# Start-up of the first input projection: queue of the first gain load and order of the first tile's matmuls

A Trainium2 kernel in raw Bass, reviewed for correctness before it was run.

## The reference

~~~python
import jax, jax.numpy as jnp
from jax import lax
import numpy as np
D_MODEL = 1024
BATCH = 1
SEQ = 512
DEPTH = 2
CHUNK = 64
EPS = 1e-6
D_RNN = 1536
RNN_BLOCKS = 16
BLOCK_W = D_RNN // RNN_BLOCKS
CONV_WIDTH = 4
LRU_C = 8.0
HEAD_DIM = 64
N_Q_HEADS = D_MODEL // HEAD_DIM
N_KV_HEADS = 2
GROUP = N_Q_HEADS // N_KV_HEADS
WINDOW = 128
WINDOW_CHUNKS = WINDOW // CHUNK
KEYS_PER_BLOCK = WINDOW_CHUNKS * CHUNK
NEG_INF = -1e30
D_FF = ((8 * D_MODEL // 3 + 255) // 256) * 256
kernel_name = "yoco_rglru_swa_sink_alibi_sandwich"
def rmsnorm(x, g):
    xf = x.astype(jnp.float32)
    y = xf * lax.rsqrt(jnp.mean(xf * xf, axis=-1, keepdims=True) + EPS)
    return (y * g.astype(jnp.float32)).astype(x.dtype)
def swiglu(h, w_gu, w_down):
    u = h @ w_gu
    return (jax.nn.silu(u[..., :D_FF]) * u[..., D_FF:]) @ w_down
def rglru_mixer(h, w_in, conv_w, conv_b, w_rg, b_rg, w_ig, b_ig, lam, w_out):
    B, S, _ = h.shape
    u = h @ w_in
    gate_br, x_br = u[..., :D_RNN], u[..., D_RNN:]
    xp = jnp.pad(x_br, ((0, 0), (CONV_WIDTH - 1, 0), (0, 0)))
    xc = conv_b + xp[:, 0:S, :] * conv_w[0]
    for k in range(1, CONV_WIDTH):
        xc = xc + xp[:, k:k + S, :] * conv_w[k]
    xb = xc.reshape(B, S, RNN_BLOCKS, BLOCK_W)
    r = jax.nn.sigmoid(jnp.einsum('bsnc,ncd->bsnd', xb, w_rg) + b_rg).reshape(B, S, D_RNN)
    i = jax.nn.sigmoid(jnp.einsum('bsnc,ncd->bsnd', xb, w_ig) + b_ig).reshape(B, S, D_RNN)
    log_a = -LRU_C * r.astype(jnp.float32) * jax.nn.softplus(-lam.astype(jnp.float32))
    a = jnp.exp(log_a)
    b = jnp.sqrt(-jnp.expm1(2.0 * log_a)) * (i * xc).astype(jnp.float32)
    def step(carry, ab):
        at, bt = ab
        carry = at * carry + bt
        return carry, carry
    _, hs = lax.scan(step, jnp.zeros((B, D_RNN), jnp.float32),
                     (jnp.swapaxes(a, 0, 1), jnp.swapaxes(b, 0, 1)))
    y = jnp.swapaxes(hs, 0, 1).astype(h.dtype) * jax.nn.gelu(gate_br)
    return y @ w_out
def window_blocks(t, nc):
    tp = jnp.pad(t, ((0, 0), (WINDOW_CHUNKS - 1, 0), (0, 0), (0, 0), (0, 0)))
    return jnp.concatenate([tp[:, j:j + nc] for j in range(WINDOW_CHUNKS)], axis=2)
def swa_sink_attention(hn, w_q, sinks, w_o, k, v):
    B, S, _ = hn.shape
    nc = S // CHUNK
    q = (hn @ w_q).reshape(B, nc, CHUNK, N_KV_HEADS, GROUP, HEAD_DIM)
    kw = window_blocks(k.reshape(B, nc, CHUNK, N_KV_HEADS, HEAD_DIM), nc)
    vw = window_blocks(v.reshape(B, nc, CHUNK, N_KV_HEADS, HEAD_DIM), nc)
    s = jnp.einsum('bcqkgd,bcwkd->bckgqw', q, kw).astype(jnp.float32) * (HEAD_DIM ** -0.5)
    rel = (jnp.arange(CHUNK)[:, None] - jnp.arange(KEYS_PER_BLOCK)[None, :]
           + (WINDOW_CHUNKS - 1) * CHUNK)
    dist = jnp.abs(rel).astype(jnp.float32)
    slopes = jnp.exp2(-8.0 * jnp.arange(1, N_Q_HEADS + 1, dtype=jnp.float32) / N_Q_HEADS)
    alibi = -slopes.reshape(N_KV_HEADS, GROUP)[:, :, None, None] * dist
    key_chunk = (jnp.arange(nc)[:, None] - (WINDOW_CHUNKS - 1)
                 + (jnp.arange(KEYS_PER_BLOCK) // CHUNK)[None, :])
    valid = (key_chunk >= 0)[None, :, None, None, None, :]
    s = jnp.where(valid, s + alibi[None, None], NEG_INF)
    sink = sinks.astype(jnp.float32).reshape(N_KV_HEADS, GROUP)[None, None, :, :, None, None]
    m = jnp.maximum(jnp.max(s, axis=-1, keepdims=True), sink)
    p = jnp.exp(s - m)
    p = p / (jnp.sum(p, axis=-1, keepdims=True) + jnp.exp(sink - m))
    o = jnp.einsum('bckgqw,bcwkd->bcqkgd', p.astype(vw.dtype), vw)
    return o.reshape(B, S, N_Q_HEADS * HEAD_DIM) @ w_o
def setup_inputs(seed: int = 0) -> dict:
    key = jax.random.key(seed)
    ks = jax.random.split(key, 24)
    n_a = DEPTH // 2
    n_b = DEPTH - n_a
    f32 = jnp.float32
    nrm = lambda k, shape, fan: jax.random.normal(k, shape, f32) * fan ** -0.5
    gain = lambda k, shape: 1.0 + 0.05 * jax.random.normal(k, shape, f32)
    a0 = jax.random.uniform(ks[9], (n_a, D_RNN), f32, 0.9, 0.999)
    sig = a0 ** (1.0 / LRU_C)
    return {
        "x": jax.random.normal(ks[0], (BATCH, SEQ, D_MODEL), f32),
        "a_w_in": nrm(ks[1], (n_a, D_MODEL, 2 * D_RNN), D_MODEL),
        "a_conv_w": nrm(ks[2], (n_a, CONV_WIDTH, D_RNN), CONV_WIDTH),
        "a_conv_b": 0.01 * jax.random.normal(ks[3], (n_a, D_RNN), f32),
        "a_w_rg": nrm(ks[4], (n_a, RNN_BLOCKS, BLOCK_W, BLOCK_W), BLOCK_W),
        "a_b_rg": 0.01 * jax.random.normal(ks[5], (n_a, RNN_BLOCKS, BLOCK_W), f32),
        "a_w_ig": nrm(ks[6], (n_a, RNN_BLOCKS, BLOCK_W, BLOCK_W), BLOCK_W),
        "a_b_ig": 0.01 * jax.random.normal(ks[7], (n_a, RNN_BLOCKS, BLOCK_W), f32),
        "a_lam": jnp.log(sig / (1.0 - sig)),
        "a_w_out": nrm(ks[8], (n_a, D_RNN, D_MODEL), D_RNN),
        "kv_norm": gain(ks[10], (D_MODEL,)),
        "w_kv": nrm(ks[11], (D_MODEL, 2 * N_KV_HEADS * HEAD_DIM), D_MODEL),
        "b_w_q": nrm(ks[12], (n_b, D_MODEL, N_Q_HEADS * HEAD_DIM), D_MODEL),
        "b_sinks": jax.random.normal(ks[13], (n_b, N_Q_HEADS), f32),
        "b_w_o": nrm(ks[14], (n_b, N_Q_HEADS * HEAD_DIM, D_MODEL), N_Q_HEADS * HEAD_DIM),
        "ffn_w_gu": nrm(ks[15], (DEPTH, D_MODEL, 2 * D_FF), D_MODEL),
        "ffn_w_down": nrm(ks[16], (DEPTH, D_FF, D_MODEL), D_FF),
        "mix_pre": gain(ks[17], (DEPTH, D_MODEL)),
        "mix_post": gain(ks[18], (DEPTH, D_MODEL)),
        "ffn_pre": gain(ks[19], (DEPTH, D_MODEL)),
        "ffn_post": gain(ks[20], (DEPTH, D_MODEL)),
    }
def reference(x, a_w_in, a_conv_w, a_conv_b, a_w_rg, a_b_rg, a_w_ig, a_b_ig, a_lam, a_w_out,
              kv_norm, w_kv, b_w_q, b_sinks, b_w_o, ffn_w_gu, ffn_w_down,
              mix_pre, mix_post, ffn_pre, ffn_post):
    B, S, _ = x.shape
    n_a = DEPTH // 2
    h = x
    k = v = None
    for l in range(DEPTH):
        hn = rmsnorm(h, mix_pre[l])
        if l < n_a:
            mix = rglru_mixer(hn, a_w_in[l], a_conv_w[l], a_conv_b[l], a_w_rg[l], a_b_rg[l],
                              a_w_ig[l], a_b_ig[l], a_lam[l], a_w_out[l])
        else:
            if l == n_a:
                kv = rmsnorm(h, kv_norm) @ w_kv
                k = kv[..., :N_KV_HEADS * HEAD_DIM].reshape(B, S, N_KV_HEADS, HEAD_DIM)
                v = kv[..., N_KV_HEADS * HEAD_DIM:].reshape(B, S, N_KV_HEADS, HEAD_DIM)
            j = l - n_a
            mix = swa_sink_attention(hn, b_w_q[j], b_sinks[j], b_w_o[j], k, v)
        h = h + rmsnorm(mix, mix_post[l])
        f = swiglu(rmsnorm(h, ffn_pre[l]), ffn_w_gu[l], ffn_w_down[l])
        h = h + rmsnorm(f, ffn_post[l])
    return h
_drawn_inputs = setup_inputs
def setup_inputs(seed=0):
    import zlib
    import numpy as np
    out = dict(_drawn_inputs(seed))
    spreads = {}
    factors = {'a_b_rg': 23.658, 'a_b_ig': 8.0}
    for name, (base, spread) in spreads.items():
        noise = np.random.default_rng([zlib.crc32(name.encode()), seed]).standard_normal(out[name].shape)
        drawn = base * np.exp(spread * noise) if base else spread * noise
        out[name] = __import__('jax').numpy.asarray(drawn.astype(out[name].dtype))
    for name, factor in factors.items():
        out[name] = (out[name] * factor).astype(out[name].dtype)
    return out
~~~

## The kernel before

This version passed the check below.

Parts that the change does not touch are left out, as marked.

~~~python
import concourse.bass as bass
from concourse import mybir
from contextlib import ExitStack
F32 = mybir.dt.float32
F32R = mybir.dt.float32r
BF16 = mybir.dt.bfloat16
I32 = mybir.dt.int32
ALU = mybir.AluOpType
ACT = mybir.ActivationFunctionType
AX = mybir.AxisListType
P = 128
D, S, R, FF = 1024, 512, 1536, 2816
DC, RC, FC = D // P, R // P, FF // P
TC = S // P
BW = 96
HD, HEADS, CHUNK = 64, 16, 64
EPS = 1e-6
MASKED = 1e33
W_COLS = 1024
T_IN = 0
T_OUT = T_IN + 32
T_GU = [T_OUT + RC, 0]
T_DN = [T_GU[0] + 2 * FC, 0]
T_KV = T_DN[0] + FC
T_K, T_V = T_KV, T_KV + 2
T_Q = T_KV + 2
Q_TILE = [T_KV + 1, T_KV + 3] + [T_Q + m for m in range(2, DC)]
T_O = T_Q + DC
T_GU[1] = T_O + DC
T_DN[1] = T_GU[1] + 2 * FC
T_END = T_DN[1] + FC
LAST_K = 4
RI_AT = [0, 256, 640 - 128]
RI_COLS = 896
R_TILE, I_TILE = 6, 7
R_CONV_W, R_CONV_B, R_BRG, R_BIG, R_LAM, R_KV, R_Q, R_ROWS = 0, 48, 60, 72, 84, 96, 104, 112
START_PARTS = [(0, 0, 4), (0, 4, 8), (1, 0, 4), (1, 4, 8), (2, 0, 8), (3, 0, 8)]
PLAIN = 3
SEVEN = FC - PLAIN
HS, HW = S // 2, W_COLS // 2
HID_RING = 8
OWN_LOADS = {10: 6, 13: 7, 17: 2, 18: 3, 19: 4, 20: 5}
OWN_ORDER = [6, 7, 2, 3, 4, 5]
AT_T3, AT_T2, AT_T4, AT_T1 = 0, 1, 2, 3
T_ORDER = [AT_T3, AT_T1, AT_T2, AT_T4]
T_LOW_ORDER = [AT_T3, AT_T2, AT_T4, AT_T1]
PAIRS_H = HEADS // 2
WIN = 3 * CHUNK
Q_BANK = [1, 3] + [2] * 6
# ... lines 50 to 88 left out
def trunk(nc, x, a_w_in, a_conv_w, a_conv_b, a_w_rg, a_b_rg, a_w_ig, a_b_ig, a_lam, a_w_out,
# ... lines 90 to 129 left out
    U = at["top"]
# ... lines 131 to 195 left out
    with ExitStack() as ctx:
        ps = ctx.enter_context(nc.psum_tensor("ps", [P, 8, S], F32))
# ... lines 198 to 217 left out
        def sem(name):
            return ctx.enter_context(nc.semaphore(name))
        x_landed = [sem(f"x_landed{c}") for c in range(TC)]
        gain_landed = sem("gain_landed")
        post_landed = sem("post_landed")
        pre_landed = sem("pre_landed")
# ... lines 224 to 238 left out
        raw_scaled = sem("raw_scaled")
        w_hi_ready = sem("w_hi_ready")
        w_lo_ready = sem("w_lo_ready")
        tiles_done = sem("tiles_done")
        acc_ready = sem("acc_ready")
# ... lines 244 to 284 left out
        first_turned = sem("first_turned")
        first_hi = sem("first_hi")
        first_lo = sem("first_lo")
        last_acc = sem("last_acc")
        last_sq = sem("last_sq")
# ... lines 290 to 338 left out
        block = ctx.enter_context(nc.Block())
        @block.sync
        def _(sp):
            def raw_free(t):
                last = raw_before(t)
                if last < 0:
                    return
                if pair_of_seven(last) is not None:
                    f, c = pair_of_seven(last)
                    sp.wait_ge(s4_ready, SEVEN * f + c + 1)
                else:
                    sp.wait_ge(w_lo_ready, upto(last))
            def chunks(t, src):
                raw_free(t)
                dst = raw[:, t % 4, :].rearrange("p (k n) -> p k n", n=P)
                sp.dma_start(dst, src).then_inc(raw_landed[t % 4], 16)
            def rows(t, src):
                raw_free(t)
                sp.dma_start(raw[:, t % 4, :], src).then_inc(raw_landed[t % 4], 16)
            def load_in(t):
                g, p = t // 8, t % 8
                half, m = (1, 3 * g + p) if p < 3 else (0, 3 * g + p - 3)
                chunks(t, win_v[:, :, half, m, :])
            def load_gates(t):
                g, which = t // 8, t % 8 - R_TILE
                if g == 0:
                    sp.wait_ge(zero_ready, 1)
                else:
                    sp.wait_ge(w_lo_ready, t - 8 + 1)
                for b, r0, n, k, p0 in ri_parts:
                    lo = RI_AT[k] + BW * b
                    sp.dma_start(ri_raw[p0:p0 + n, which, lo:lo + BW], rg_v[which][r0:r0 + n, b, g, :])\
                        .then_inc(ri_landed[which], 16)
            def load_gains(b):
                if b == 0:
                    sp.wait_ge(w_lo_ready, T_OUT)
                else:
                    sp.wait_ge(h_ready, TC * b)
                sp.dma_start(gpost[:, :], gain_post[b].broadcast_to([P, D])).then_inc(post_landed, 16)
                if b == 0 or b == 2:
                    if b == 2:
                        sp.wait_ge(hn_ready, TC)
                    sp.dma_start(gpre[:, :], gain_pre[b].broadcast_to([P, D])).then_inc(pre_landed, 16)
            def load_x(c):
                sp.dma_start(h[:, c, :], x[0, c * P:(c + 1) * P, :]).then_inc(x_landed[c], 16)
            sp.dma_start(gain_row[:, :], mix_pre[0:1, :]).then_inc(gain_landed, 16)
            load_x(0)
            load_x(1)
            load_in(0)
            load_x(2)
            load_x(3)
            for t in range(1, 4):
                load_in(t)
            sp.dma_start(r_rows[0:48, :], a_conv_w[0].rearrange("w (c p) -> (w c) p", p=P)).then_inc(params_landed, 16)
            for row, v in ((R_CONV_B, a_conv_b[0]), (R_BRG, a_b_rg[0].rearrange("n c -> (n c)")),
                           (R_BIG, a_b_ig[0].rearrange("n c -> (n c)")), (R_LAM, a_lam[0])):
                sp.dma_start(r_rows[row:row + 12, :], v.rearrange("(c p) -> c p", p=P)).then_inc(params_landed, 16)
            for row, v in ((R_KV, kv_norm), (R_Q, mix_pre[1])):
                sp.dma_start(r_rows[row:row + 8, :], v.rearrange("(c p) -> c p", p=P)).then_inc(params_landed, 16)
            sp.dma_start(sinks_in[:, :], b_sinks[0:1, :].broadcast_to([P, HEADS])).then_inc(params_landed, 16)
            for t in range(4, T_OUT):
                if is_gate_tile(t):
                    load_gates(t)
                else:
                    load_in(t)
            for k in range(RC):
                rows(T_OUT + k, wout_v[k])
                if k == 4:
                    load_gains(0)
            def load_ffn(f):
                for p in range(2 * FC):
                    chunks(T_GU[f] + p, gu_v[f][:, :, p % 2, p // 2, :])
                    if p == 10:
                        load_gains(2 * f + 1)
                for k in range(FC):
                    rows(T_DN[f] + k, dn_v[f][k])
                    if f == 0 and k in OWN_LOADS:
                        load_own_queries(OWN_LOADS[k])
            def load_queries(m):
                t = Q_TILE[m]
                raw_free(t)
                for g in range(2):
                    dst = raw_of(t).rearrange("p (k n) -> p k n", n=P)[:, :, HD * g:HD * g + HD]
                    sp.dma_start(dst, q_v[:, :, g, m, :]).then_inc(raw_landed[t % 4], 16)
            def load_own_queries(m):
                if m < 6:
                    sp.wait_ge(hidlo_ready, 2 * HID_RING)
                else:
                    sp.wait_ge(hid_ready, FC)
                i = own_raw(Q_TILE[m])
                for g in range(2):
                    dst = raw_of(Q_TILE[m]).rearrange("p (k n) -> p k n", n=P)[:, :, HD * g:HD * g + HD]
                    sp.dma_start(dst, q_v[:, :, g, m, :]).then_inc(own_landed[i], 16)
            load_ffn(0)
            chunks(T_K, kv_v[:, :, 0, :])
# ... lines 434 to 436 left out
            for m in range(DC):
                t = T_O + m
                raw_free(t)
                for g in range(2):
                    sp.dma_start(raw[HD * g:HD * g + HD, t % 4, :], o_v[g, m, :, :]).then_inc(raw_landed[t % 4], 16)
                if m == 0:
                    load_gains(2)
            load_ffn(1)
            for t in range(TC - 1):
                sp.wait_ge(h_ready, 3 * TC + t + 1)
                sp.dma_start(out[0, t * P:(t + 1) * P, :], h[:, t, :]).then_inc(out_stored, 16)
            for half in range(2):
                sp.wait_ge(h_ready, 4 * TC + half)
                cols = slice(half * S, half * S + S)
                sp.dma_start(out[0, S - P:S, cols], h[:, TC - 1, cols]).then_inc(out_stored, 16)
            sp.wait_ge(out_stored, 16 * (TC + 1))
        @block.gpsimd
        def _(pool):
# ... lines 455 to 465 left out
            nc.gpsimd.iota(dist_i[:, :], pattern=[[-1, WIN]], base=CHUNK, channel_multiplier=1)\
                .then_inc(consts_ready, 1)
            pool.wait_ge(w_hi_ready, 1)
            nc.gpsimd.tensor_tensor(w_lo[:, 0, :], raw[:, 0, :], w_hi[:, 0, :].bitcast(F32), ALU.subtract)\
                .then_inc(w_lo_ready, 1)
            def scale_rows(t):
                if own_raw(t) is None:
# ... lines 473 to 478 left out
                nc.gpsimd.tensor_tensor(tile, tile, gains, ALU.mult).then_inc(raw_scaled, 1)
            for m in OWN_ORDER:
                scale_rows(Q_TILE[m])
            for t in range(T_KV, T_Q + 2):
                scale_rows(t)
            pool.wait_ge(tiles_done, upto(T_DN[0] + FC - 1))
            nc.gpsimd.memset(v_diag[:, :, :, :], 0.0)
            nc.gpsimd.memset(k_hi[:, 0:CHUNK].bitcast(F32), 0.0)
            nc.gpsimd.memset(k_lo[:, 0:CHUNK].bitcast(F32), 0.0).then_inc(kpad_ready, 1)
        @block.scalar
        def _(act):
            def split_hi(t):
                if t >= T_END:
                    return
                if is_gate_tile(t):
                    which = t % 8 - R_TILE
                    act.wait_ge(ri_landed[which], 96 * (t // 8 + 1))
                elif T_KV <= t < T_O:
                    act.wait_ge(raw_scaled, scaled_index(t) + 1)
                else:
                    act.wait_ge(raw_landed[t % 4], raw_count(t))
                if early_place(t) is not None:
                    if t < T_KV:
                        act.wait_ge(ylo_ready, RC)
                    elif t < T_GU[1]:
                        act.wait_ge(hidlo_ready, HID_RING)
                    else:
                        act.wait_ge(o_ready, PAIRS_H)
                elif t >= 4 and pair_of_seven(t - 4) is not None:
                    f = pair_of_seven(t - 4)[0]
                    act.wait_ge([p2_done, p6_done, p3_done, p5_done][t % 4], SEVEN * (f + 1))
                elif t >= 4:
                    act.wait_ge(tiles_done, upto(t - 4))
                if is_gate_tile(t):
                    nc.scalar.copy(w_hi[:, t % 4, 0:RI_COLS], ri_raw[:, t % 8 - R_TILE, :]).then_inc(w_hi_ready, 1)
                else:
                    nc.scalar.copy(halves(t)[0], raw_of(t)).then_inc(w_hi_ready, 1)
            def root_mean_square(n, src):
                nc.scalar.activation(junk[:, :], src, ACT.Square, scale=D ** -0.5, accum_out=ss[:, n:n + 1])\
                    .then_inc(sq_ready, 1)
                act.wait_ge(sq_ready, n + 1)
                nc.scalar.activation(std[:, n:n + 1], ss[:, n:n + 1], ACT.Sqrt, bias=eps[:, 0:1]).then_inc(std_ready, 1)
            def x_high(b, t):
                act.wait_ge(turned, TC * b + t + 1)
                nc.scalar.copy(x_hi[:, :, t * P:(t + 1) * P], turned_in(t)).then_inc(xhi_ready, 1)
            act.wait_ge(eps_ready, 1)
            nc.scalar.activation(std[:, 32:33], eps[:, 0:1], ACT.Sqrt)
            def square_x(t):
                act.wait_ge(x_landed[t], 16)
                if t == 0:
                    act.wait_ge(ident_ready, 1)
                root_mean_square(pre_at(-1, t), h[:, t, :])
            def first_high(i):
                t, k0, k1 = START_PARTS[i]
                act.wait_ge(first_turned, i + 1)
                nc.scalar.copy(x_hi[:, k0:k1, t * P:(t + 1) * P], turned_in(t)[:, k0:k1, :]).then_inc(first_hi, 1)
            square_x(0)
            square_x(1)
            split_hi(0)
            for i in range(4):
                first_high(i)
            square_x(2)
            split_hi(1)
            square_x(3)
            first_high(4)
            split_hi(2)
            first_high(5)
            act.wait_ge(lam_abs, 1)
            nc.scalar.activation(sp_t[:, 1, :], sp_t[:, 0, :], ACT.Exp, scale=-1.0).then_inc(lam_exp, 1)
            def tanh_i(g):
                for j in range(3):
                    c = 3 * g + j
                    act.wait_ge(tiles_done, 8 * g + I_TILE + 1)
                    if g > 0:
                        act.wait_ge(ylo_ready, c - 2)
                    nc.scalar.activation(t_i[:, j, :], bank((12 * g + 9 + j) % 8), ACT.Tanh,
                                         bias=half_b[:, RC + c:RC + c + 1], scale=0.5).then_inc(ti_ready, 1)
            def tanh_r(g):
                for j in range(3):
                    c = 3 * g + j
                    if c == 0:
                        act.wait_ge(params_ready, 1)
                    act.wait_ge(tiles_done, 8 * g + R_TILE + 1)
                    if g > 0:
                        act.wait_ge(state_ready, c - 2)
                    nc.scalar.activation(t_u[:, j, :], bank((12 * g + 6 + j) % 8), ACT.Tanh,
                                         bias=half_b[:, c:c + 1], scale=0.5).then_inc(tr_ready, 1)
            def exp_tanh(g):
                act.wait_ge(tr_ready, 3 * g + 3)
                for j in range(3):
                    c = 3 * g + j
# ... lines 570 to 656 left out
            def ffn(f):
# ... lines 658 to 668 left out
                def a_high(c):
# ... lines 670 to 673 left out
                    else:
                        act.wait_ge(tiles_done, upto(T + 4))
                    nc.scalar.copy(w_hi[:, 0, :], raw[:, t % 4, :]).then_inc(hi_a, 1)
                def s_high(c):
                    act.wait_ge(s2_ready, n0 + c + 1)
                    if c > 0:
                        act.wait_ge(p6_done, n0 + c)
                    else:
                        act.wait_ge(tiles_done, upto(T + 5))
                    nc.scalar.copy(w_hi[:, 1, :], work[:, 0, :]).then_inc(hi_s, 1)
                def s4_high(c):
                    act.wait_ge(s4_ready, n0 + c + 1)
                    if c > 0:
                        act.wait_ge(p3_done, n0 + c)
                    nc.scalar.copy(w_hi[:, 2, 0:HW], work[:, 1, HW:]).then_inc(hi_4, 1)
                def a22_high(c):
                    t = T + 2 * (PLAIN + c) + 1
# ... lines 691 to 693 left out
                    else:
                        act.wait_ge(tiles_done, upto(T + 2))
                    nc.scalar.copy(w_hi[:, 2, HW:], raw[:, t % 4, HW:]).then_inc(hi_22, 1)
                def s1_high(c):
                    act.wait_ge(s1_ready, n0 + c + 1)
                    if c > 0:
                        act.wait_ge(p5_done, n0 + c)
                    else:
                        act.wait_ge(tiles_done, upto(T + 3))
                    nc.scalar.copy(w_hi[:, 3, 0:HW], work[:, 1, 0:HW]).then_inc(hi_1, 1)
                def keep_p1(c):
                    act.wait_ge(p1_done, n0 + c + 1)
                    if n0 + c > 0:
                        act.wait_ge(c11_ready, n0 + c)
                    nc.scalar.copy(m1[:, :], ps[:, 3 * (c % 2), 0:HS]).then_inc(m1_ready, 1)
                def keep_p7(c):
                    act.wait_ge(p7_done, n0 + c + 1)
                    if n0 + c > 0:
                        act.wait_ge(c22_ready, n0 + c)
                    nc.scalar.copy(m7[:, :], ps[:, 3 * (c % 2) + 1, 0:HS]).then_inc(m7_ready, 1)
                def keep_p1_p6(c):
                    act.wait_ge(p6_done, n0 + c + 1)
                    if n0 + c > 0:
                        act.wait_ge(c21_ready, n0 + c)
                    nc.scalar.copy(u2[:, :], ps[:, 3 * (c % 2), 0:HS]).then_inc(u2_ready, 1)
                def silu_11(c):
                    act.wait_ge(c11_ready, n0 + c + 1)
                    first = hid[:, PLAIN + c, 0:HS]
                    nc.scalar.activation(first, first, ACT.Silu).then_inc(silu11, 1)
                def silu_12(c):
                    act.wait_ge(p3_done, n0 + c + 1)
                    nc.scalar.activation(hid[:, PLAIN + c, HS:], ps[:, 3 * (c % 2), 0:HS], ACT.Silu).then_inc(silu_ready, 1)
                def hid_high(k):
                    act.wait_ge(hid_ready, FC * f + k + 1)
# ... lines 728 to 864 left out
        def _(dve):
# ... lines 866 to 869 left out
            def split_lo(t):
                if t >= T_END:
                    return
                dve.wait_ge(w_hi_ready, upto(t))
                if t == 1:
                    dve.wait_ge(w_lo_ready, 1)
                if is_gate_tile(t):
                    v.tensor_tensor(w_lo[:, t % 4, 0:RI_COLS], ri_raw[:, t % 8 - R_TILE, :],
                                    w_hi[:, t % 4, 0:RI_COLS].bitcast(F32), ALU.subtract).then_inc(w_lo_ready, 1)
                else:
                    hi, lo = halves(t)
                    v.tensor_tensor(lo, raw_of(t), hi.bitcast(F32), ALU.subtract).then_inc(w_lo_ready, 1)
            def reciprocal(n):
                dve.wait_ge(std_ready, n + 1)
# ... lines 884 to 901 left out
            def first_low(i):
                t, k0, k1 = START_PARTS[i]
                dve.wait_ge(first_hi, i + 1)
                tok = slice(t * P, (t + 1) * P)
                v.tensor_tensor(x_lo[:, k0:k1, tok], turned_in(t)[:, k0:k1, :], x_hi[:, k0:k1, tok].bitcast(F32),
                                ALU.subtract).then_inc(first_lo, 1)
            for i in range(4):
                normalise_x(i)
# ... lines 910 to 917 left out
            dve.wait_ge(rows_ready, 1)
            v.tensor_copy(rnn[:, :], ps[:, 3, 0:R_ROWS]).then_inc(rnn_ready, 1)
            dve.wait_ge(rnn_ready, 1)
            lam = rnn[:, R_LAM:R_LAM + RC]
# ... lines 922 to 1076 left out
            def ffn(f):
# ... lines 1078 to 1125 left out
                def a_low(c):
                    dve.wait_ge(hi_a, n0 + c + 1)
                    v.tensor_tensor(w_lo[:, 0, :], gate_w(c), w_hi[:, 0, :].bitcast(F32), ALU.subtract).then_inc(lo_a, 1)
                def s_low(c):
                    dve.wait_ge(hi_s, n0 + c + 1)
                    v.tensor_tensor(w_lo[:, 1, :], work[:, 0, :], w_hi[:, 1, :].bitcast(F32), ALU.subtract).then_inc(lo_s, 1)
                def a22_low(c):
                    dve.wait_ge(hi_22, n0 + c + 1)
                    v.tensor_tensor(w_lo[:, 2, HW:], up_w(c)[:, HW:], w_hi[:, 2, HW:].bitcast(F32), ALU.subtract)\
                        .then_inc(lo_22, 1)
                def s1_low(c):
                    dve.wait_ge(hi_1, n0 + c + 1)
                    v.tensor_tensor(w_lo[:, 3, 0:HW], s1, w_hi[:, 3, 0:HW].bitcast(F32), ALU.subtract).then_inc(lo_1, 1)
                def s4_low(c):
                    dve.wait_ge(hi_4, n0 + c + 1)
                    v.tensor_tensor(w_lo[:, 2, 0:HW], s4, w_hi[:, 2, 0:HW].bitcast(F32), ALU.subtract).then_inc(lo_4, 1)
                def gate_1(c):
                    dve.wait_ge(p2_done, n0 + c + 1)
# ... lines 1144 to 1153 left out
                def up_2(c):
                    dve.wait_ge(p5_done, n0 + c + 1)
                    dve.wait_ge(m7_ready, n0 + c + 1)
                    v.tensor_tensor(up[:, c % 2, HS:], ps[:, 3 * (c % 2), 0:HS], m7[:, :], ALU.add).then_inc(c22_ready, 1)
                def gated_seven(c):
                    dve.wait_ge(silu_ready, FC * f + PLAIN + c + 1)
# ... lines 1160 to 1328 left out
            for half in range(2):
                cols = slice(half * S, half * S + S)
                v.scalar_tensor_tensor(out=h[:, TC - 1, cols], in0=work[:, 1, cols], scalar=r, in1=h[:, TC - 1, cols],
                                       op0=ALU.mult, op1=ALU.add).then_inc(h_ready, 1)
        @block.tensor
        def _(pe):
            def products(out_ps, hi_w, lo_w, hi_x, lo_x, first, final):
                nc.tensor.matmul(out_ps, hi_w, hi_x, start=first, stop=False)
                nc.tensor.matmul(out_ps, hi_w, lo_x, start=False, stop=False)
                return nc.tensor.matmul(out_ps, lo_w, hi_x, start=False, stop=final)
            def tile_ready(t):
                pe.wait_ge(w_lo_ready, upto(t))
            def columns(t, b, ks=range(DC), tok=slice(0, S)):
                hi, lo = halves(t)
                for k in ks:
                    cols = slice(k * P, k * P + P)
                    ins = products(ps[:, b, tok], hi[:, cols], lo[:, cols], x_hi[:, k, tok], x_lo[:, k, tok],
                                   k == 0, k == DC - 1)
                return ins
            def rows(t, tok, hi, lo, first, final, halves=(0, 1)):
                for half in halves:
                    n = slice(half * S, half * S + S)
                    nc.tensor.matmul(bank(2 * tok + half), hi, w_hi[:, t % 4, n], start=first, stop=False)
                    nc.tensor.matmul(bank(2 * tok + half), hi, w_lo[:, t % 4, n], start=False, stop=False)
                for half in halves:
                    n = slice(half * S, half * S + S)
                    ins = nc.tensor.matmul(bank(2 * tok + half), lo, w_hi[:, t % 4, n], start=False, stop=final)
                return ins
            def turn(b, t, src):
                pe.wait_ge(hn_ready, TC * b + t + 1)
                for k in range(DC):
                    ins = nc.tensor.transpose(turned_in(t)[:, k, :], src[:, k * P:(k + 1) * P], ident[:, :])
                ins.then_inc(turned, 1)
            def token_half(b, i, first_tile, half):
# ... lines 1363 to 1365 left out
                pe.wait_ge(xlo_ready, TC * b + 2 * half + 2)
                ins = columns(t, i, tok=slice(half * S // 2, (half + 1) * S // 2))
                if half == 1:
                    ins.then_inc(tiles_done, 1)
            def down(b, first_tile, n_tiles, hi, lo, order, bank_free, k_ready, ahead=0):
                for t in (order if ahead else []):
                    bank_free(t)
                    for k in range(ahead):
                        if t == order[0]:
                            tile_ready(first_tile + k)
                            k_ready(k)
                        tok = slice(t * P, (t + 1) * P)
                        ins = rows(first_tile + k, t, hi(k)[:, tok], lo(k)[:, tok], k == 0, False)
                        if t == order[-1]:
                            ins.then_inc(tiles_done, 1)
                for k in range(ahead, n_tiles - LAST_K):
                    tile_ready(first_tile + k)
                    k_ready(k)
                    for t in order:
                        if k == 0:
                            bank_free(t)
                        tok = slice(t * P, (t + 1) * P)
                        ins = rows(first_tile + k, t, hi(k)[:, tok], lo(k)[:, tok], k == 0, False)
                    ins.then_inc(tiles_done, 1)
            def drain(b, t, ks, first_tile, n_tiles, hi, lo, k_ready):
                tok = slice(t * P, (t + 1) * P)
                for k in ks:
                    if t == 0:
                        tile_ready(first_tile + k)
                        k_ready(k)
                    ins = rows(first_tile + k, t, hi(k)[:, tok], lo(k)[:, tok], False, k == n_tiles - 1)
                    if t == TC - 1:
                        ins.then_inc(tiles_done, 1)
                    if k == n_tiles - 1 and t < TC - 1:
                        ins.then_inc(acc_ready, 1)
            def drain_half(t, k, half, first_tile, n_tiles, hi, lo, k_ready):
                tok = slice(t * P, (t + 1) * P)
                ins = rows(first_tile + k, t, hi(k)[:, tok], lo(k)[:, tok], False, False, (half,))
                if t == TC - 1 and half == 1:
                    ins.then_inc(tiles_done, 1)
            def boundary(b, first_tile, n_tiles, hi, lo, k_ready):
# ... lines 1407 to 1410 left out
                if b == 3:
                    drain(b, 2, range(k0, n_tiles), *args)
                    for half in range(2):
                        tok = slice(S - P, S)
                        for k in range(k0, n_tiles):
                            ins = rows(first_tile + k, TC - 1, hi(k)[:, tok], lo(k)[:, tok], False, k == n_tiles - 1,
                                       (half,))
                        ins.then_inc(last_acc, 1)
                    return
                drain(b, 2, range(k0, k0 + 2), *args)
                turn(b, 0, work[:, 1, :])
                drain(b, 2, range(k0 + 2, n_tiles), *args)
                drain(b, 3, range(k0, k0 + 1), *args)
                drain_half(3, k0 + 1, 0, *args)
                turn(b, 1, work[:, 1, :])
                drain_half(3, k0 + 1, 1, *args)
                drain(b, 3, range(k0 + 2, n_tiles), *args)
                t = first_tile + n_tiles
                token_half(b, 0, t, 0)
                turn(b, 2, work[:, 1, :])
                token_half(b, 1, t, 0)
                token_half(b, 2, t, 0)
                turn(b, 3, work[:, 1, :])
                token_half(b, 3, t, 0)
                token_half(b, 0, t, 1)
                token_half(b, 1, t, 1)
                if b == 1:
                    columns(t + 2, 2, range(5), slice(S // 2, S))
                else:
                    token_half(b, 2, t, 1)
            pe.wait_ge(ident_ready, 1)
            pe.wait_ge(gain_landed, 16)
            for half in range(2):
                ins = nc.tensor.matmul(bank(6 + half), ones_row[:, :], gain_row[:, half * S:half * S + S], start=True,
                                       stop=True)
            ins.then_inc(gain_spread, 1)
            def first_turn(i):
                t, k0, k1 = START_PARTS[i]
                pe.wait_ge(first_hn, i + 1)
                for k in range(k0, k1):
                    ins = nc.tensor.transpose(turned_in(t)[:, k, :], work[:, t % 2, k * P:(k + 1) * P], ident[:, :])
                ins.then_inc(first_turned, 1)
            def first_half(i):
                tile_ready(i)
                for part in range(2):
                    pe.wait_ge(first_lo, 3 + part)
                    columns(i, i, range(4 * part, 4 * part + 4), slice(0, S // 2))
            for i in range(4):
                first_turn(i)
            first_half(0)
            first_turn(4)
            first_half(1)
            first_turn(5)
            first_half(2)
            pe.wait_ge(params_landed, 16 * 8)
            nc.tensor.transpose(ps[:, 3, 0:R_ROWS], r_rows[0:R_ROWS, :], ident[0:R_ROWS, 0:R_ROWS]).then_inc(rows_ready, 1)
            pe.wait_ge(first_lo, 6)
            for i in range(3):
                columns(i, i, tok=slice(S // 2, S)).then_inc(tiles_done, 1)
            def gate_bank_free(n, g):
                if n < 3:
                    return
                if n == 3:
                    pe.wait_ge(rnn_ready, 1)
                if n < 8:
                    return
                before, j = (n - 8) // 12, (n - 8) % 12
                sem_of = [conv_ready, gelu_ready, tr_ready, ti_ready][j // 3]
                pe.wait_ge(sem_of, 3 * before + j % 3 + 1)
            def block_gates(g):
                t = [8 * g + R_TILE, 8 * g + I_TILE]
                def gate_bank(which, m):
                    return (12 * g + 6 + 3 * which + m) % 8
                def part(which, k, m, rows, n, last):
                    cols = slice(RI_AT[k] + P * m, RI_AT[k] + P * m + P)
                    w, xs = [(w_hi, xc_hi), (w_hi, xc_lo), (w_lo, xc_hi)][n]
                    return nc.tensor.matmul(bank(gate_bank(which, m)), w[rows, t[which] % 4, cols], xs[rows, k, :],
                                            start=False, stop=last and n == 2)
                for m, which in ((0, 0), (1, 0), (0, 1), (1, 1), (2, 0), (2, 1)):
                    tile_ready(t[which])
                    pe.wait_ge(xclo_ready, 3 * g + m + 1)
                    gate_bank_free(12 * g + 6 + 3 * which + m, g)
                    cols = slice(RI_AT[m] + P * m, RI_AT[m] + P * m + P)
                    products(bank(gate_bank(which, m)), w_hi[:, t[which] % 4, cols], w_lo[:, t[which] % 4, cols],
                             xc_hi[:, m, :], xc_lo[:, m, :], True, False)
                def beside(which):
                    for n in range(3):
                        part(which, 1, 0, slice(0, 64), n, True)
                        ins = part(which, 1, 2, slice(64, P), n, True)
                    return ins
                def across(first, last):
                    for n in range(3):
                        part(first, 0, 1, slice(96, P), n, last)
                        ins = part(1 - first, 2, 1, slice(0, 32), n, last)
                    return ins
                across(0, False).then_inc(gates_across, 1)
                beside(0)
                beside(1)
# ... lines 1509 to 1530 left out
            def ffn(f):
# ... lines 1532 to 1537 left out
                def quarter(b, slot, col, x_at, first):
                    for j in range(DC // 2):
                        cols = slice(col + j * P, col + j * P + P)
                        hi, lo = x_at(j)
                        start = first and j == 0
                        nc.tensor.matmul(ps[:, b, 0:HS], w_hi[:, slot, cols], hi, start=start, stop=False,
                                         skip_group_check=True)
                        nc.tensor.matmul(ps[:, b, 0:HS], w_hi[:, slot, cols], lo, start=False, stop=False,
                                         skip_group_check=True)
                        ins = nc.tensor.matmul(ps[:, b, 0:HS], w_lo[:, slot, cols], hi, start=False,
                                               stop=j == DC // 2 - 1, skip_group_check=True)
                    return ins
                def x_part(k0, half):
                    tok = slice(HS * half, HS * half + HS)
                    return lambda j: (x_hi[:, k0 + j, tok], x_lo[:, k0 + j, tok])
                def t_part(i):
                    def at(j):
# ... lines 1555 to 1560 left out
                def product_3(c):
                    pe.wait_ge(c22_ready, n0 + c + 1)
                    pe.wait_ge(lo_4, n0 + c + 1)
                    quarter(3 * (c % 2), 2, 0, x_part(4, 1), False).then_inc(p3_done, 1)
                def seven(c):
                    X = 3 * (c % 2)
                    Y, Z = X + 1, X + 2
# ... lines 1568 to 1580 left out
                    pe.wait_ge(m1_ready, n0 + c + 1)
                    quarter(X, 1, HW, t_part(AT_T2), False).then_inc(p6_done, 1)
                    if c > 0:
                        product_3(c - 1)
                    t_made(c, AT_T4)
                    pe.wait_ge(lo_22, n0 + c + 1)
                    pe.wait_ge(m7_ready, n0 + c + 1)
                    quarter(Y, 2, HW, t_part(AT_T4), False).then_inc(p4_done, 1)
                    t_made(c, AT_T1)
                    pe.wait_ge(lo_1, n0 + c + 1)
                    pe.wait_ge(u2_ready, n0 + c + 1)
                    quarter(X, 3, 0, t_part(AT_T1), False).then_inc(p5_done, 1)
                for c in range(SEVEN):
                    seven(c)
# ... lines 1595 to 1613 left out
            def turn_v():
                pe.wait_ge(vdiag_ready, 1)
                for half in range(2):
                    for c in range(4):
                        src = v_diag[:, 4 * half + c, :, :].rearrange("p g n -> p (g n)")
                        ins = nc.tensor.transpose(turned_v(half)[:, c, :], src, ident[:, :])
                    ins.then_inc(v_turned, 1)
            def scores(m):
# ... lines 1622 to 1626 left out
                for pair in range(2):
# ... lines 1628 to 1634 left out
                    ins.then_inc(s_ready, 1)
            def queries(m, ks):
                if ks[0] == 0:
                    tile_ready(Q_TILE[m])
# ... lines 1639 to 1643 left out
            def turn_p(m):
# ... lines 1645 to 1649 left out
                else:
                    pe.wait_ge(v_ready, 2)
                def turn_part(c, rows, j, part):
                    n = rows.stop - rows.start
                    col = (c // 2) * P + (CHUNK if n == CHUNK and rows.start == 0 else 0)
# ... lines 1655 to 1729 left out
_INS = ["x", "a_w_in", "a_conv_w", "a_conv_b", "a_w_rg", "a_b_rg", "a_w_ig", "a_b_ig", "a_lam", "a_w_out", "kv_norm",
        "w_kv", "b_w_q", "b_sinks", "b_w_o", "ffn_w_gu", "ffn_w_down", "mix_pre", "mix_post", "ffn_pre", "ffn_post"]
def kernel(**inputs):
# ... lines 1733 to 1737 left out
    for name in _INS:
        a = np.ascontiguousarray(inputs[name])
        arrays[f"in_{name}"] = a
        args.append(nc.dram_tensor(f"in_{name}", a.shape, mybir.dt.from_np(a.dtype), kind="ExternalInput").ap())
    args.append(nc.dram_tensor("result", (1, S, D), F32, kind="ExternalOutput").ap())
# ... lines 1743 to 1746 left out
~~~

## The change

The change shortens the head of the kernel. The first norm gain row is loaded from the Activation queue, so the first token loads leave the sync queue sooner. The first weight tile's product over the first 256 tokens is reordered into high·high, low·high and high·low passes, each waiting only for the operand it reads. TensorE can then start on `w_hi` and `x_hi` while GpSimd still forms `w_lo` and VectorE still forms `x_lo`.

~~~diff
--- before.py
+++ after.py
@@ -380,9 +380,8 @@
                         sp.wait_ge(hn_ready, TC)
                     sp.dma_start(gpre[:, :], gain_pre[b].broadcast_to([P, D])).then_inc(pre_landed, 16)
             def load_x(c):
                 sp.dma_start(h[:, c, :], x[0, c * P:(c + 1) * P, :]).then_inc(x_landed[c], 16)
-            sp.dma_start(gain_row[:, :], mix_pre[0:1, :]).then_inc(gain_landed, 16)
             load_x(0)
             load_x(1)
             load_in(0)
             load_x(2)
@@ -520,8 +519,9 @@
                 nc.scalar.activation(std[:, n:n + 1], ss[:, n:n + 1], ACT.Sqrt, bias=eps[:, 0:1]).then_inc(std_ready, 1)
             def x_high(b, t):
                 act.wait_ge(turned, TC * b + t + 1)
                 nc.scalar.copy(x_hi[:, :, t * P:(t + 1) * P], turned_in(t)).then_inc(xhi_ready, 1)
+            act.dma_start(gain_row[:, :], mix_pre[0:1, :]).then_inc(gain_landed, 16)
             act.wait_ge(eps_ready, 1)
             nc.scalar.activation(std[:, 32:33], eps[:, 0:1], ACT.Sqrt)
             def square_x(t):
                 act.wait_ge(x_landed[t], 16)
@@ -1454,11 +1454,26 @@
                 tile_ready(i)
                 for part in range(2):
                     pe.wait_ge(first_lo, 3 + part)
                     columns(i, i, range(4 * part, 4 * part + 4), slice(0, S // 2))
+            def very_first_half():
+                tok = slice(0, S // 2)
+                pe.wait_ge(w_hi_ready, 1)
+                for part in range(2):
+                    ks = range(4 * part, 4 * part + 4)
+                    pe.wait_ge(first_hi, 3 + part)
+                    for k in ks:
+                        nc.tensor.matmul(ps[:, 0, tok], w_hi[:, 0, k * P:k * P + P], x_hi[:, k, tok], start=k == 0, stop=False)
+                    pe.wait_ge(w_lo_ready, 1)
+                    for k in ks:
+                        nc.tensor.matmul(ps[:, 0, tok], w_lo[:, 0, k * P:k * P + P], x_hi[:, k, tok], start=False, stop=False)
+                    pe.wait_ge(first_lo, 3 + part)
+                    for k in ks:
+                        nc.tensor.matmul(ps[:, 0, tok], w_hi[:, 0, k * P:k * P + P], x_lo[:, k, tok], start=False,
+                                         stop=k == DC - 1)
             for i in range(4):
                 first_turn(i)
-            first_half(0)
+            very_first_half()
             first_turn(4)
             first_half(1)
             first_turn(5)
             first_half(2)
~~~

## The check

The check is the build for the chip, then a run in the instruction-level simulator with its race detector on. The run must end, and the outputs must be finite and agree with the reference within bounds. The ways it can end:

A. it passes
B. a data race: two accesses to the same memory (SBUF, PSUM or DRAM) that nothing orders, a PSUM bank conflict among them
C. a semaphore race: a wait that different increments can meet, or an increment or clear that is not ordered with a wait and can change what the wait sees
D. deadlock or hang: instructions wait on each other for ever, whether the build finds the cycle, the simulator stops, or the run times out
E. NaN or inf turns up in an output or on the way
F. wrong values: finite, but they differ from the reference by more than the check allows
G. a read of memory that was never written or still holds another tile's data, or an access out of bounds
H. the build refuses the kernel: no space, an operand or instruction that the hardware rules do not allow, or a check of the builder such as low-precision accumulation
I. the chip stops the program with an error

## The review, before the run

**Bank 0 between the transposes and the first product (least trusted).** `very_first_half` writes `ps[:, 0, 0:256]`. The old `first_half(0)` waited `first_lo` ≥ 3 before its first matmul. The new code waits only `w_hi_ready` ≥ 1 and `first_hi` ≥ 3. The old wait may have guarded the bank as well as the operand, so the location of `turned_in(0)` decides the matter.

Its definition is left out, but `boundary` pins it down.
- `rows` accumulates token t in `bank(2 * tok + half)`.
- `turn(b, 0, ...)` runs in the middle of `drain(b, 2, ...)`, so banks 4–7 still hold open sums and banks 2–3 hold token 1.
- `turn` waits only `hn_ready` ≥ TC·b+1, which covers token 0 alone. Banks 0 and 1 are therefore the only ones free.

`turned_in(t)` is thus banks 2t and 2t+1. This agrees with the gain row being spread into banks 6 and 7, which token 3's transposes take last. It also agrees with `START_PARTS` splitting token 0 at k = 4, the bank edge.

So bank 0 holds token 0, k = 0..3, and it has two readers:
- ACT `first_high(0)` is covered by `first_hi` ≥ 3.
- DVE `first_low(0)` reads `turned_in(t)[:, k0:k1, :]` and increments `first_lo`. Nothing that TensorE waits on before its first matmul implies this read is done.

These remaining waits were tried as an indirect order.
- `first_hn` ≥ 4 comes from `normalise_x(0..3)`, which precede the low parts in the DVE stream.
- `first_high` waits `first_turned`, never `first_lo`.
- `w_hi_ready` comes from ACT's `split_hi(0)`.
- `w_lo_ready` ≥ 1 comes from GpSimd, and it is waited on only after four matmuls have already written the bank.

The wait `first_lo` ≥ 3 now stands after eight matmuls into bank 0.

The timing is close too. After `normalise_x(2)`, DVE still runs `normalise_x(3)` and then `first_low(0)` over 512 PSUM columns. In that time TensorE and ACT finish `first_turn(2)`, `first_turn(3)` and `first_high(2)`. The write and the read can overlap, and if the write lands first, `x_lo` is computed from a partial product. The Trainium skill's PSUM page also makes simultaneous access by two engines to one bank and quadrant a collision, even at disjoint columns.

**x_hi operands: safe.** Tokens 0 and 1 at k 0..3 are parts 0 and 2, so `first_hi` ≥ 3. At k 4..7 they are parts 1 and 3, so ≥ 4.

**x_lo operands: safe.** `first_lo` ≥ 3 + part precedes each high·low pass.

**w_hi and w_lo slot 0: safe.** GpSimd makes the first `w_lo_ready` increment, and DVE waits for it at `t == 1`. Slot 0 is reused for tile 4 only after `tiles_done`, which still comes from the second token half.

**Other banks: safe.** `very_first_half` ends having waited `first_lo` ≥ 4, so `first_half(1)` and `first_half(2)` find banks 1 and 2 read out.

**Accumulation flags: safe.** There is one `start` at k = 0 of the first pass and one `stop` at k = 7 of the last. The 24 products are the same, in another order. The second token half starts later in the same bank, when this group has closed.

**gain_row: safe.** One DMA on ACT adds 16 to `gain_landed`, and TensorE waits 16 before reading. ACT issues it before any wait, so no cycle arises. A plain copy is legal from that queue.

**Deadlock: none found.** At `first_hi` and `first_lo`, TensorE waits for ACT and DVE work whose inputs are the four `first_turn` calls already issued.

**Build: safe.** Shapes and dtypes match those `columns` passed.

Chances: A 6%, B 87%, C 1%, D 1%, E 1%, F 2%, G 1%, H 1%, I 0%.

Forecast: B

## The result

The version failed with a data race.

~~~text
PsumBankConflict: PSUM bank conflict (core 0): PE WRITE(ps) and the earlier DVE READ(ps) both use PSUM bank 0, partitions 0-31, and nothing orders them: the earlier instruction is DVE instruction #7 and engine PE is only synchronized with DVE instructions through #6. Two engines may not access one 2048-byte PSUM bank within the same 32-partition quadrant at the same time, reads included and whether or not their bytes overlap (here partitions 0-127 on DVE and 0-127 on PE): the bank is one single-ported RAM per partition and the hardware does not arbitrate. On trn2 the NEFF runs to completion and NRT reports TRAINIUM_NC_ERROR_TYPE_PSUM_COLLISION (NRT_EXEC_COMPLETED_WITH_ERR, code 1004), a colliding read can return corrupted data and a colliding Activation or DVE write is mostly dropped; measured for every pairing of a PE write, an Activation read or write and a DVE read or write in one block, clean across quadrants and across banks. Order the two with a semaphore wait, or put them on different banks. (neuron-cc's scheduler fences such pairs, in a pass concourse does not run; Tile serializes the accesses to each PSUM bank.)
Prior Instruction I-2799 : DVE TensorTensor wait:S[first_hi]>=1 out=[dt.float32r@x_lo_51_set:[[4096, 128], [512, 4], [1, 128]]] in=[dt.float32@ps_set:[[4096, 128], [1, 512]], dt.float32@x_hi_50_set:[[4096, 128], [512, 4], [1, 128]]] op=AluOpType.subtract  update:S[first_lo]++1
Current Instruction I-5409 :  PE Matmult wait:S[first_hi]>=3 out=[dt.float32@ps_set:[[4096, 128], [1, 256]]] in=[dt.float32r@x_hi_50_set:[[4096, 128], [1, 256]], dt.float32r@w_hi_53_set:[[4096, 128], [1, 128]]] start_tensor_calc=True stop_tensor_calc=False tile_size=(128, 128) tile_position=(0, 0) 
~~~

## The repair

A later version passed the same check. Against the failing version:

~~~diff
--- before.py
+++ after.py
@@ -1452,18 +1452,19 @@
                 ins.then_inc(first_turned, 1)
             def first_half(i):
                 tile_ready(i)
                 for part in range(2):
                     pe.wait_ge(first_lo, 3 + part)
                     columns(i, i, range(4 * part, 4 * part + 4), slice(0, S // 2))
             def very_first_half():
                 tok = slice(0, S // 2)
                 pe.wait_ge(w_hi_ready, 1)
+                pe.wait_ge(first_lo, 2)
                 for part in range(2):
                     ks = range(4 * part, 4 * part + 4)
                     pe.wait_ge(first_hi, 3 + part)
                     for k in ks:
                         nc.tensor.matmul(ps[:, 0, tok], w_hi[:, 0, k * P:k * P + P], x_hi[:, k, tok], start=k == 0, stop=False)
                     pe.wait_ge(w_lo_ready, 1)
                     for k in ks:
                         nc.tensor.matmul(ps[:, 0, tok], w_lo[:, 0, k * P:k * P + P], x_hi[:, k, tok], start=False, stop=False)
                     pe.wait_ge(first_lo, 3 + part)
~~~

## Why

**The fault.** `very_first_half` writes PSUM bank 0 without waiting until VectorE has finished reading the transposed tokens that lie there.

The bank is used three ways in the start-up:
- `first_turn(0)` transposes token 0, k = 0..3, into it. `START_PARTS[0]` is `(0, 0, 4)`.
- ScalarE (`first_high(0)`) and VectorE (`first_low(0)`) each read those 512 columns, to form `x_hi` and `x_lo`.
- The first product then reuses the bank through `ps[:, 0, tok]`.

The old `first_half(0)` made TensorE wait `pe.wait_ge(first_lo, 3 + part)` before its first matmul. That wait served two purposes: `x_lo` was complete, and VectorE had left bank 0. The new order keeps the wait only in front of the high·low pass, where `x_lo` is an operand. By then eight matmuls of part 0 have been issued into the bank.

**How the message comes about.** The prior instruction waits `S[first_hi]>=1`, reads 512 columns of `ps` from offset 0, writes four 128-column blocks of `x_lo` and increments `first_lo`. `first_low(i)` waits `first_hi` ≥ i + 1, so this is `first_low(0)`.

The current instruction waits `S[first_hi]>=3`, writes 256 columns from offset 0 and has `start_tensor_calc=True`. It is the k = 0 matmul of the first pass.

Before that matmul, the latest printed wait of TensorE on VectorE's work is `first_hn` ≥ 4, in `first_turn(3)`. `first_hi` and `w_hi_ready` are raised by ScalarE, whose `first_high` waits `first_turned` and never `first_lo`. So no chain leads from the end of `first_low(0)` to the matmul. The tool says the same: TensorE is synchronised with VectorE through #6, and the read is #7. The wait `first_hi` ≥ 3 does cover ScalarE's read of the bank.

**The repair.** One line, `pe.wait_ge(first_lo, 2)`, stands before the first matmul. `first_low(0)` and `first_low(1)` make the first two increments of `first_lo`, each on completion of the subtract that reads PSUM. When the wait passes, VectorE's read of bank 0 is over. This cures the fault: the write is now ordered after the read, and the version passed the check. The overlap with `first_low(2)` and `first_low(3)` is kept, because the high·low pass still waits for 3 and 4.

By the code, `first_lo` ≥ 1 would cover bank 0, since `START_PARTS[1]` is token 0, k = 4..7, in bank 1, which `very_first_half` does not write. That smaller wait was not run.

**Unrelated lines.** The load of `gain_row` on the Activation queue and the regrouping into three passes are unchanged by the repair, so neither was at fault in itself.

**Not settled.** The message reports missing order. It does not show that the two accesses overlapped in time. The definition of `turned_in` is left out, but the printed access patterns fix the bank for this pair.

## On a chip

Yes, if the two accesses meet: the Trainium skill's PSUM page says the hardware does not arbitrate such a collision, that the run ends with status 1004 and that a colliding read mostly returns wrong data. By the code, if the write lands first, `x_lo` of token 0 at k = 0 and 1, the 256 columns written, would be formed from a partial product instead of the transposed tokens. How often the two would meet on a chip is not shown.

## The review in hindsight

The review was right, and the deciding step was treating the removed wait as a possible guard on the bank: "The old wait may have guarded the bank as well as the operand". It then placed `turned_in(0)` from `boundary`, named `first_low(0)` as the uncovered reader, and followed the waits on `first_hn`, `first_hi`, `w_hi_ready` and `w_lo_ready` back to their sources. The tool reported exactly that pair.

One small flaw lies in the timing paragraph. It sets `normalise_x(3)` plus `first_low(0)` against `first_turn(2)`, `first_turn(3)` and `first_high(2)`. But `first_turn(3)` waits `first_hn` ≥ 4, so TensorE cannot pass it until `normalise_x(3)` is done, as the review's own list of waits says. The window is only `first_low(0)` against what follows that wait, narrower than the paragraph suggests. The verdict does not depend on it, because the check asks for order and not for an overlap in time.

## What to carry to other kernels

When a wait is moved later because its operand is needed later, ask what else it protected, above all the release of a PSUM bank that the next instruction overwrites. List every reader of that bank, on each engine, and find for each a wait before the first write. A semaphore raised by one reader (`first_hi` here) does not by itself say that another reader of the same data is done; check whether the one waits for the other. Waiting on the early count that frees the bank can keep the rest of the overlap, as `first_lo` ≥ 2 did here.
